# A change to a kernel

A Trainium2 kernel in Tile. Each change is traced through the code before it is run; then its result is given, and at the end why.

## The inputs

From the reference program:

~~~python
D_MODEL = 1024
BATCH = 1
SEQ = 1024
DEPTH = 2
EPS = 1e-6
D_FF = 4 * D_MODEL
N_EVEN = (DEPTH + 1) // 2
N_ODD = DEPTH // 2
CHUNK = 128
BLOCK_Q = 128
REL_BUCKETS = 32
REL_MAX_DIST = 128
N_BIAS_HEADS = 8
SSD_D_INNER = D_MODEL
SSD_HEAD_DIM = 64
SSD_HEADS = SSD_D_INNER // SSD_HEAD_DIM
SSD_GROUPS = 4
SSD_STATE = 128
SSD_CONV = 4
SSD_CONV_CH = SSD_D_INNER + 2 * SSD_GROUPS * SSD_STATE
DIFF_HEADS = N_BIAS_HEADS
DIFF_HEAD_DIM = D_MODEL // (2 * DIFF_HEADS)
DIFF_QK = DIFF_HEADS * 2 * DIFF_HEAD_DIM
DIFF_V = DIFF_HEADS * 2 * DIFF_HEAD_DIM
EVEN_SPLITS = (SSD_D_INNER, SSD_CONV_CH, SSD_HEADS, DIFF_QK, DIFF_QK, DIFF_V)
EVEN_IN = sum(EVEN_SPLITS)
EVEN_MIX = SSD_D_INNER + DIFF_V
RET_HEADS = 4
RET_QK_DIM = 128
RET_V_DIM = 256
ROPE_BASE = 10000.0
SWA_HEADS = N_BIAS_HEADS
SWA_KV_HEADS = 2
SWA_HEAD_DIM = 64
WINDOW = 128
ODD_IN = sum(ODD_SPLITS)
ODD_MIX = RET_HEADS * RET_V_DIM + SWA_HEADS * SWA_HEAD_DIM
_drawn_inputs = setup_inputs
def setup_inputs(seed: int = 0) -> dict:
    key = jax.random.key(seed)
    ks = jax.random.split(key, 24)
    def nrm(k, shape, scale):
        return jax.random.normal(k, shape, jnp.float32) * scale
    dt0 = jnp.exp(jax.random.uniform(ks[11], (N_EVEN, SSD_HEADS), jnp.float32,
                                     minval=math.log(1e-3), maxval=math.log(1e-1)))
    return {
        "x": nrm(ks[0], (BATCH, SEQ, D_MODEL), 1.0),
        "c": nrm(ks[1], (BATCH, D_MODEL), 1.0),
        "rel_bias": nrm(ks[2], (REL_BUCKETS, N_BIAS_HEADS), 0.5),
        "norm_gains": 1.0 + nrm(ks[3], (DEPTH, 4, D_MODEL), 0.05),
        "mod_w": nrm(ks[4], (DEPTH, 2, D_MODEL, 3 * D_MODEL), D_MODEL ** -0.5),
        "mod_b": nrm(ks[5], (DEPTH, 2, 3 * D_MODEL), 0.02),
        "mlp_w1": nrm(ks[6], (DEPTH, D_MODEL, D_FF), D_MODEL ** -0.5),
        "mlp_w2": nrm(ks[7], (DEPTH, D_FF, D_MODEL), D_FF ** -0.5),
        "e_w_in": nrm(ks[8], (N_EVEN, D_MODEL, EVEN_IN), D_MODEL ** -0.5),
        "e_conv_w": nrm(ks[9], (N_EVEN, SSD_CONV, SSD_CONV_CH), SSD_CONV ** -0.5),
        "e_conv_b": nrm(ks[10], (N_EVEN, SSD_CONV_CH), 0.02),
        "e_dt_bias": dt0 + jnp.log(-jnp.expm1(-dt0)),
        "e_A_log": jnp.log(jax.random.uniform(ks[12], (N_EVEN, SSD_HEADS), jnp.float32, minval=1.0, maxval=16.0)),
        "e_D": 1.0 + nrm(ks[13], (N_EVEN, SSD_HEADS), 0.05),
        "e_ssd_norm": 1.0 + nrm(ks[14], (N_EVEN, SSD_D_INNER), 0.05),
        "e_lambda": nrm(ks[15], (N_EVEN, 4, DIFF_HEAD_DIM), 0.1),
        "e_diff_norm": 1.0 + nrm(ks[16], (N_EVEN, 2 * DIFF_HEAD_DIM), 0.05),
        "e_w_out": nrm(ks[17], (N_EVEN, EVEN_MIX, D_MODEL), EVEN_MIX ** -0.5),
        "o_w_in": nrm(ks[18], (N_ODD, D_MODEL, ODD_IN), D_MODEL ** -0.5),
        "o_sinks": nrm(ks[19], (N_ODD, SWA_HEADS), 0.5),
        "o_w_out": nrm(ks[20], (N_ODD, ODD_MIX, D_MODEL), ODD_MIX ** -0.5),
    }
def setup_inputs(seed=0):
    import zlib
    import numpy as np
    out = dict(_drawn_inputs(seed))
    spreads = {}
    factors = {'e_conv_b': 5.84, 'e_D': 8.0, 'o_sinks': 8.0}
    for name, (base, spread) in spreads.items():
        noise = np.random.default_rng([zlib.crc32(name.encode()), seed]).standard_normal(out[name].shape)
        drawn = base * np.exp(spread * noise) if base else spread * noise
        out[name] = jnp.asarray(drawn.astype(out[name].dtype))
    for name, factor in factors.items():
        out[name] = (out[name] * factor).astype(out[name].dtype)
    return out
~~~

## The kernel

This version passes the check below. Parts that the changes do not touch are left out, as marked.

~~~python
import math
from collections import deque
from contextlib import ExitStack
import concourse.bass as bass
import concourse.tile as tile
from concourse import mybir
from concourse._compat import with_exitstack
F32 = mybir.dt.float32
F32R = mybir.dt.float32r
BF16 = mybir.dt.bfloat16
AF = mybir.ActivationFunctionType
ALU = mybir.AluOpType
AX = mybir.AxisListType
PSUM = bass.MemoryType.PSUM
DRAM = bass.MemoryType.DRAM
P = 128
D = 1024
NT = 8
EPS = 1e-6
EARLY = 150
LAM_INIT = 0.8 - 0.6 * math.exp(-0.3 * 0)
@with_exitstack
def trunk(ctx: ExitStack, tc: tile.TileContext, x, c, rel_bias, norm_gains, mod_w, mod_b, mlp_w1, mlp_w2,
          e_w_in, e_conv_w, e_conv_b, e_dt_bias, e_A_log, e_D, e_ssd_norm, e_lambda, e_diff_norm, e_w_out,
          o_w_in, o_sinks, o_w_out, k_mat, k_onehot, k_mask, k_rope, k_ret, out, subs=(0, 1, 2, 3)):
# ... lines 26 to 28 left out
    const = ctx.enter_context(tc.tile_pool(name="const", bufs=1))
    wp = ctx.enter_context(tc.tile_pool(name="wp", bufs=4))
    hp = ctx.enter_context(tc.tile_pool(name="hp", bufs=1))
    pg = ctx.enter_context(tc.tile_pool(name="pg", bufs=2, space=PSUM))
    pw = ctx.enter_context(tc.tile_pool(name="pw", bufs=2, space=PSUM))
    pt = ctx.enter_context(tc.tile_pool(name="pt", bufs=2, space=PSUM))
    dp = ctx.enter_context(tc.tile_pool(name="dp", bufs=1, space=DRAM))
    kmat = const.tile([P, 4, P], F32, name="kmat")
    nc.sync.dma_start(out=kmat, in_=k_mat.rearrange("n p c -> p n c"))
    ident, upper, ones = kmat[:, 0], kmat[:, 1], kmat[:, 3]
    expo = const.tile([P, 1], F32, name="expo")
    nc.gpsimd.memset(expo, -0.5)
    rows = wp.tile([P, 2, P], F32, tag="raw", name="rows", bufs=2)
    nc.gpsimd.memset(rows[:, 1], 0.0)
    cols = const.tile([P, 2, P], F32, name="cols")
    nc.sync.dma_start(out=rows[0:8, 0], in_=c[0].rearrange("(k p) -> k p", p=P))
    for s in range(4):
# ... lines 46 to 48 left out
        nc.sync.dma_start(out=rows[40 + 16 * s:56 + 16 * s, 0],
                          in_=mod_b[l, j, 0:2 * D].rearrange("(k p) -> k p", p=P))
# ... lines 51 to 54 left out
    for i in range(2):
        pc = pt.tile([P, 512], F32, tag="t", name=f"pcols{i}")
        nc.tensor.transpose(pc[:, 0:P], rows[:, i], ident)
        nc.vector.tensor_copy(out=cols[:, i], in_=pc[:, 0:P])
    cact = const.tile([P, 8], F32, name="cact")
    th0 = const.tile([P, 8], F32, name="th0")
    nc.scalar.activation(th0, cols[:, 0, 0:8], AF.Tanh, scale=0.5)
    nc.vector.scalar_tensor_tensor(out=cact, in0=th0, scalar=1.0, in1=cols[:, 0, 0:8], op0=ALU.add, op1=ALU.mult)
    nc.vector.tensor_scalar(out=cact, in0=cact, scalar1=0.5, scalar2=None, op0=ALU.mult)
    stat = ctx.enter_context(tc.tile_pool(name="stat", bufs=4))
# ... lines 65 to 74 left out
    bg_n = [0]
    def bg():
        for _ in range(min(bg_n[0], len(bgq))):
            bgq.popleft()()
    def split_w(shape, src):
        wh = wp.tile(shape, F32R, tag="wh", name="wh")
# ... lines 81 to 85 left out
        raw = wp.tile([P, 8, n], F32, tag="raw", name="raw", bufs=2)
# ... lines 87 to 89 left out
    def load_fm(w, c0, nft):
        res = []
        for f in range(0, nft, 2):
            n = min(2, nft - f) * P
            raw = raw_cols(w, c0 + f * P, n)
            for i in range(n // P):
                res.append(split_w([P, 8, P], raw[:, :, i * P:(i + 1) * P]))
        return res
    def load_group(w, r0):
        res = {}
        raws = []
        for fp in range(2):
            raw = wp.tile([P, 2, D], F32, tag="raw", name="raw", bufs=2)
# ... lines 103 to 110 left out
    gg = const.tile([P, D], F32, name="gg")
# ... lines 112 to 114 left out
    def fin_cols(s, pshift, pscale):
        a = const.tile([P, 8], F32, tag=f"a{s}", name=f"a{s}")
        b = const.tile([P, 8], F32, tag=f"b{s}", name=f"b{s}")
        mb = cols[:, 0, 40 + 16 * s:56 + 16 * s]
        nc.vector.tensor_tensor(out=b, in0=pshift, in1=mb[:, 0:8], op=ALU.add)
        nc.vector.tensor_tensor(out=a, in0=pscale, in1=mb[:, 8:16], op=ALU.add)
        nc.vector.scalar_tensor_tensor(out=a, in0=a, scalar=1.0, in1=cols[:, 0, 8 + 8 * s:16 + 8 * s],
                                       op0=ALU.add, op1=ALU.mult)
        mcol[s] = (a, b)
    def mod_first(boot, s, between):
# ... lines 125 to 128 left out
        mb = cols[:, 0, 40 + 16 * s:56 + 16 * s]
        for cp in range(4):
            ps = pg.tile([P, 512], F32, tag="g", name="pmod")
            for third in range(2):
                c0 = third * D + cp * 256
# ... lines 134 to 143 left out
            c2 = slice(cp * 2, cp * 2 + 2)
            nc.vector.tensor_tensor(out=b[:, c2], in0=ps[:, 0:2], in1=mb[:, cp * 2:cp * 2 + 2], op=ALU.add)
            nc.vector.tensor_tensor(out=a[:, c2], in0=ps[:, 2:4], in1=mb[:, 8 + cp * 2:10 + cp * 2], op=ALU.add)
            nc.vector.scalar_tensor_tensor(out=a[:, c2], in0=a[:, c2], scalar=1.0,
                                           in1=cols[:, 0, 8 + 8 * s + cp * 2:10 + 8 * s + cp * 2],
                                           op0=ALU.add, op1=ALU.mult)
            between(cp)
    def mod_tasks(s, third, fin):
        w, _ = mod_src(s)
        st = {}
        def block(kb):
            def go():
                if kb == 0:
                    st["acc"] = const.tile([P, D], F32, tag="macc", name="macc")
                acc = st["acc"]
                raw = wp.tile([P, 2, D], F32, tag="raw", name="raw", bufs=2)
                nc.sync.dma_start(out=raw, in_=w[kb * 256:(kb + 1) * 256, third * D:(third + 1) * D]
# ... lines 161 to 172 left out
    def gate_tasks(s):
        l, j = s // 2, s % 2
        def fin(acc):
            nc.sync.dma_start(out=gg, in_=mod_b[l, j, 2 * D:3 * D].partition_broadcast(P))
            for cc in range(2):
                sl = slice(cc * 512, (cc + 1) * 512)
                ps = pt.tile([P, 512], F32, tag="t", name="pgate")
                mm(ps, lhsT=ones, rhs=acc[:, sl], start=True, stop=True)
                nc.vector.tensor_tensor(out=gg[:, sl], in0=ps, in1=gg[:, sl], op=ALU.add)
            gp = const.tile([P, D], F32, tag="macc", name="gpost")
# ... lines 183 to 185 left out
    def col_tasks(s):
        st = {}
        def fin_t(which):
            def fin(acc):
                ps = pt.tile([P, 512], F32, tag="t", name="pmc")
# ... lines 191 to 200 left out
    xd = {s: dp.tile([NT, P, D], F32, tag=f"xd{s}", name=f"xd{s}") for s in range(3)}
    class Half:
        pass
    class Ypool:
        def __init__(self, boot=False):
            self.stack = ExitStack()
            self.u = self.stack.enter_context(tc.tile_pool(name="boot" if boot else "up", bufs=17, side="right",
                                                           reuse_waits="tile"))
            self.tmp = self.stack.enter_context(tc.tile_pool(name="tmp", bufs=2, side="right", reuse_waits="tile"))
            self.y = self.stack.enter_context(tc.tile_pool(name="yp", bufs=1, side="right", reuse_waits="tile"))
            self.Y = [None] * NT
        def close(self):
            self.stack.close()
    def pre_norm(yp, t, xsrc):
        junk = yp.tmp.tile([P, D], BF16, tag="junk", name="junk")
        ss = stat.tile([P, 1], F32, tag="ss2", name="ss2")
        nc.scalar.activation(junk, xsrc, AF.Square, accum_out=ss)
        r = rstd_of(ss, D)
        nc.vector.tensor_scalar(out=yp.Y[t], in0=xsrc, scalar1=r, scalar2=None, op0=ALU.mult)
    def post(yp, t, s):
        Y = yp.Y[t]
        junk = yp.tmp.tile([P, D], BF16, tag="junk", name="junk")
        ss = stat.tile([P, 1], F32, tag="ss", name="ss")
        nc.scalar.activation(junk, Y, AF.Square, accum_out=ss)
        r = rstd_of(ss, D)
        xt = yp.tmp.tile([P, D], F32, tag="x", name="xt")
# ... lines 227 to 233 left out
    def new_hT(hf):
        return tuple(hp.tile([P, 8, 512], F32R, tag=f"{n}{hf}", name=f"{n}{hf}") for n in ("hh", "hl"))
    def hT_cols(yp, hf, s, h, ks):
        a, b = mcol[s]
        hh, hl = h
        for k in ks:
            ps = pt.tile([P, 512], F32, tag="t", name="pht")
            for i in range(4):
                nc.tensor.transpose(ps[:, i * P:(i + 1) * P], yp.Y[hf * 4 + i][:, k * P:(k + 1) * P], ident)
# ... lines 243 to 246 left out
    def make_hT(yp, hf, s):
        h = new_hT(hf)
        hT_cols(yp, hf, s, h, range(8))
        return h
    hT = [None, None]
    def fm_unit(blk, hf):
        wh, wl = blk
        hh, hl = hT[hf]
        ps = pg.tile([P, 512], F32, tag="g", name="pg")
        for k in range(8):
            mm(ps, lhsT=wh[:, k], rhs=hh[:, k], start=(k == 0), stop=False)
            mm(ps, lhsT=wh[:, k], rhs=hl[:, k], start=False, stop=False)
            mm(ps, lhsT=wl[:, k], rhs=hh[:, k], start=False, stop=(k == 7))
        return ps
    def out_unit(yp, us, blks, t, cc, first):
        ps = pg.tile([P, 512], F32, tag="g", name="pg")
        tl = slice((t % 4) * P, (t % 4 + 1) * P)
        for f in range(4):
            uh, ul = us[t // 4][f]
# ... lines 266 to 269 left out
        if first and cc == 0 and yp.Y[t] is None:
            yp.Y[t] = yp.y.tile([P, D], F32, tag=f"Y{t}", name=f"Y{t}")
        dst = yp.Y[t][:, cc * 512:(cc + 1) * 512]
        if first:
# ... lines 274 to 276 left out
    def out_group(yp, us, blks, s, first, last):
        if not last:
            for cc in range(2):
                for t in range(NT):
                    out_unit(yp, us, blks, t, cc, first)
        else:
            xs = {}
            for t in range(NT):
                for cc in range(2):
                    out_unit(yp, us, blks, t, cc, first)
# ... lines 287 to 301 left out
    def mlp(yp, s, late):
        l = s // 2
        for ch in range(8):
            bg_n[0] = 1 if ch > 0 else 0
            blks = load_fm(mlp_w1[l], ch * 512, 4)
            us = [[], []]
            for hf in range(2):
                if ch == 0 and hf == 1:
                    late()
                for ft in range(4):
                    ps = fm_unit(blks[ft], hf)
# ... lines 313 to 319 left out
                    us[hf].append((uh, ul))
            gb = load_group(mlp_w2[l], ch * 512)
            if ch == 0:
                yp.Y = [None] * NT
            late = out_group(yp, us, gb, s, ch == 0, ch == 7)
        return late
    def tok_unit(blks, t, n):
        ps = pg.tile([P, 512], F32, tag="g", name="pg")
        hh, hl = hT[t // 4]
        tl = slice((t % 4) * P, (t % 4 + 1) * P)
        for k0, nk, (wh, wl) in blks:
            for i in range(nk):
# ... lines 332 to 336 left out
    def proj_tok(w, c0, n, evac, early=False, ts=range(NT)):
        raw = raw_cols(w, c0, n)
# ... lines 339 to 342 left out
        if early:
            units(range(4))
            return lambda: units(range(4, NT))
        units(ts)
    def proj_fm(w, c0, nft, evac, early=False):
        blks = load_fm(w, c0, nft)
        if early:
            for f, blk in enumerate(blks):
                evac(f, 0, fm_unit(blk, 0))
            def rest():
                for f, blk in enumerate(blks):
                    evac(f, 1, fm_unit(blk, 1))
            return rest
        for f, blk in enumerate(blks):
            for hf in range(2):
                evac(f, hf, fm_unit(blk, hf))
    def silu2(pool, dst, src, n):
# ... lines 360 to 376 stand in the diff
            nc.vector.tensor_tensor(out=ks[oth, m, sl], in0=ps[own, :], in1=ks[own, m, sl].bitcast(F32),
                                    op=ALU.subtract)
    def qk(ps, q, mq, ks, mk, qsl, ksl):
        qh, ql = q
        mm(ps, lhsT=qh[:, mq, qsl], rhs=ks[:, mk, ksl], start=True, stop=False)
        rows_ = slice(mk * 64, mk * 64 + 64)
        mm(ps, lhsT=ql[rows_, qsl], rhs=ks[rows_, mk, ksl], start=False, stop=True)
    def softplus(pool, v):
        n = v.shape[1]
        t = [pool.tile([P, n], F32, tag=f"sp{i}", name=f"sp{i}") for i in range(4)]
        nc.vector.scalar_tensor_tensor(out=t[0], in0=v, scalar=-1.0, in1=v, op0=ALU.mult, op1=ALU.max)
        nc.scalar.activation(t[0], t[0], AF.Exp, scale=-1.0)
        nc.vector.tensor_scalar(out=t[1], in0=t[0], scalar1=2.0, scalar2=None, op0=ALU.add)
        nc.vector.reciprocal(out=t[1], in_=t[1])
        nc.vector.tensor_tensor(out=t[0], in0=t[0], in1=t[1], op=ALU.mult)
        nc.vector.tensor_tensor(out=t[1], in0=t[0], in1=t[0], op=ALU.mult)
        nc.vector.tensor_scalar(out=t[2], in0=t[1], scalar1=1.0 / 17, scalar2=None, op0=ALU.mult)
        for d in (15, 13, 11, 9, 7, 5, 3):
            nc.vector.scalar_tensor_tensor(out=t[2], in0=t[2], scalar=1.0 / d, in1=t[1], op0=ALU.add, op1=ALU.mult)
        nc.vector.scalar_tensor_tensor(out=t[2], in0=t[2], scalar=1.0, in1=t[0], op0=ALU.add, op1=ALU.mult)
# ... lines 397 to 431 stand in the diff
                    nc.scalar.copy(out=uh, in_=ps)
                    nc.vector.tensor_tensor(out=ul, in0=ps, in1=uh.bitcast(F32), op=ALU.subtract)
                else:
                    nc.scalar.activation(uh, ps, AF.Copy, scale=col)
                    nc.vector.scalar_tensor_tensor(out=ul, in0=ps, scalar=col, in1=uh.bitcast(F32),
                                                   op0=ALU.mult, op1=ALU.subtract)
            return dst
        def finish(self):
            yp = Ypool()
# ... lines 441 to 451 stand in the diff
                        out_unit(yp, [None, us], self.gb, t, cc, i == 1)
            n = len(self.order)
            for i in range(2, n):
# ... lines 455 to 461 stand in the diff
    vd = dp.tile([8, P * 384], F32, name="vd")
    def bias_rows(boot):
        rb = boot.tile([32, 8], F32, name="rb", bufs=1)
        nc.sync.dma_start(out=rb, in_=rel_bias)
        rbb = const.tile([32, 8, P], F32, tag="macc", name="rbb")
        nc.vector.tensor_copy(out=rbb, in_=rb.unsqueeze(2).broadcast_to([32, 8, P]))
        one = wp.tile([32, 384], F32, tag="wh", name="onehot")
        nc.sync.dma_start(out=one, in_=k_onehot)
        msk = wp.tile([P, 384], F32, tag="wl", name="msk")
        nc.sync.dma_start(out=msk, in_=k_mask[0, 0:384].partition_broadcast(P))
        v = hp.tile([P, 8, 384], F32, tag="hl1", name="vrows")
# ... lines 473 to 479 left out
    def even_mixer(prev, late):
        bg_n[0] = 0
# ... lines 482 to 484 left out
        yd = [dp.tile([P, 8, 512], F32, tag=f"ye{g}", name=f"ye{g}") for g in range(4)]
        ssq = const.tile([P, 8, 4], F32, name="ssq")
        with ExitStack() as st:
            mp = st.enter_context(tc.tile_pool(name="ssd", bufs=1, side="right", reuse_waits="tile"))
            cw = mp.tile([P, 5, 16], F32, name="cw")
            nc.vector.tensor_scalar(out=cw[:, 0:4], in0=cols[:, 1, 0:64].rearrange("p (i k) -> p i k", i=4),
                                    scalar1=0.5, scalar2=None, op0=ALU.mult)
            nc.vector.tensor_scalar(out=cw[:, 4], in0=cols[:, 0, 104:120], scalar1=0.5, scalar2=None, op0=ALU.mult)
            hv = mp.tile([P, 3, 16], F32, name="hv")
            for i, src in enumerate((e_dt_bias, e_A_log, e_D)):
# ... lines 495 to 503 left out
            def time_steps():
# ... lines 505 to 511 left out
                for lhs, dst in ((upper, ecs), (kmat[:, 2], d2e), (ones, cdec)):
                    ps = pt.tile([P, 512], F32, tag="t", name="pcs")
                    mm(ps[:, 0:P], lhsT=lhs, rhs=dA.rearrange("p c h -> p (c h)"), start=True, stop=True)
                    nc.scalar.activation(dst.rearrange("p c h -> p (c h)"), ps[:, 0:P], AF.Exp)
            def conv_in(c0, early=False):
                xc = mp.tile([P, 3 + D], F32, tag="xc", name="xc", bufs=2)
                nc.gpsimd.memset(xc[:, 0:3], 0.0)
                put = lambda f, hf, ps: nc.scalar.copy(out=xc[:, 3 + hf * 512:515 + hf * 512], in_=ps)
                if not early:
                    return xc, proj_fm(w, c0, 1, put)
                with tc.high_priority(offset=EARLY):
                    return xc, proj_fm(w, c0, 1, put, True)
            conv_b = None
            for g in range(4):
                zs = mp.tile([P, 8, 256], F32, tag="zs", name="zs", bufs=2)
                if g == 0:
                    blks = []
                    for k0, nk in ((0, 3), (3, 3), (6, 2)):
                        raw = wp.tile([P, nk, 272], F32, tag="raw", name="raw", bufs=2)
                        rows_w = w[k0 * P:(k0 + nk) * P]
# ... lines 532 to 534 left out
                        blks.append((k0, nk, split_w([P, nk, 272], raw)))
# ... lines 536 to 540 left out
                    with tc.high_priority(offset=EARLY):
                        z_dt(range(4))
                    conv_b = conv_in(2048, early=True)
                    z_dt(range(4, NT))
# ... lines 545 to 548 left out
                def conv(key, ft, c0, given=None):
                    xc, rest = given or conv_in(c0)
                    if rest:
                        rest()
                    ft_c = ft
                    h = mp.tile([P, D], F32, tag="ch", name="ch", bufs=2)
                    nc.vector.tensor_scalar(out=h, in0=xc[:, 0:D], scalar1=cw[:, 0, ft_c:ft_c + 1],
                                            scalar2=cw[:, 4, ft_c:ft_c + 1], op0=ALU.mult, op1=ALU.add)
                    for i in range(1, 4):
                        nc.vector.scalar_tensor_tensor(out=h, in0=xc[:, i:i + D], scalar=cw[:, i, ft_c:ft_c + 1],
                                                       in1=h, op0=ALU.mult, op1=ALU.add)
                    o = mp.tile([P, D], F32, tag=f"fm{key}", name=f"fm{key}")
# ... lines 561 to 568 left out
                hsl = slice(4 * g, 4 * g + 4)
                for ci in range(NT):
                    sl = slice(ci * P, (ci + 1) * P)
# ... lines 572 to 574 left out
                    for i, (eng, src) in enumerate(((nc.vector, dAh.bitcast(F32)), (nc.gpsimd, dAl))):
# ... lines 576 to 580 left out
                    mm(ps[:, 1, 0:P], lhsT=fm["b"][:, sl], rhs=fm["c"][:, sl], start=True, stop=True)
# ... lines 582 to 586 left out
                    px = pt.tile([P, 512], F32, tag="t", name="pxt")
                    for i, key in enumerate(("x0", "x1", "b")):
                        nc.tensor.transpose(px[:, i * P:(i + 1) * P], fm[key][:, sl], ident)
# ... lines 590 to 599 left out
                    py = pt.tile([P, 512], F32, tag="t", name="py")
# ... lines 601 to 603 left out
                    if ci:
                        mm(py[:, 256:512], lhsT=fm["c"][:, sl], rhs=state, start=True, stop=True)
# ... lines 606 to 613 left out
                    nc.sync.dma_start(out=yd[g // 2][:, ci, (g % 2) * 256:(g % 2) * 256 + 256],
                                      in_=y.rearrange("p r d -> p (r d)"))
                    if ci < NT - 1:
# ... lines 617 to 630 left out
        nc.vector.tensor_scalar(out=ssum, in0=ssum, scalar1=1.0 / D, scalar2=EPS, op0=ALU.mult, op1=ALU.add)
        nc.gpsimd.tensor_tensor(out=rs, in0=ssum, in1=expo.broadcast_to([P, 8]), op=ALU.pow)
        with ExitStack() as st:
            mp = st.enter_context(tc.tile_pool(name="diff", bufs=1, side="right", reuse_waits="tile"))
            dn = const.tile([P, 1], F32, name="dn")
            nc.vector.tensor_scalar(out=dn, in0=cols[:, 1, 64:65], scalar1=1.0 - LAM_INIT, scalar2=None, op0=ALU.mult)
# ... lines 637 to 642 left out
            nc.scalar.activation(lsum, lsum, AF.Exp)
            nlam = mp.tile([P, 1], F32, name="nlam")
            nc.vector.scalar_tensor_tensor(out=nlam, in0=lsum[:, 1:2], scalar=-LAM_INIT, in1=lsum[:, 0:1],
                                           op0=ALU.add, op1=ALU.subtract)
            vs = {}
            def v_half(h):
                if h % 2 == 1 and h < 7 or h == 0:
                    vs[(h + 1) // 2] = mp.tile([P, 8, 256], F32, tag="v", name="v", bufs=2)
                if h < 7:
                    i = (h + 1) // 2
# ... lines 653 to 668 stand in the diff
                    both = pw.tile([P, 2, 512], F32, tag="s", name="psc2") if nk <= 512 else None
                    for m in range(2):
# ... lines 671 to 677 stand in the diff
                                                       op0=ALU.add, op1=ALU.max, accum_out=mx[:, 0:1])
                        if nk > near:
                            nc.vector.reduce_max(out=mx[:, 1:2], in_=ps[:, 0:nk - near], axis=AX.X)
                            nc.vector.tensor_scalar(out=mx[:, 2:3], in0=mx[:, 0:1], scalar1=mx[:, 1:2], scalar2=-1.0,
                                                    op0=ALU.max, op1=ALU.mult)
                        else:
                            nc.vector.tensor_scalar(out=mx[:, 2:3], in0=mx[:, 0:1], scalar1=-1.0, scalar2=None,
                                                    op0=ALU.mult)
                        p = mp.tile([P, D], F32, tag=f"p{m}", name=f"p{m}", bufs=2 - m)
                        nc.scalar.activation(p[:, 0:nk], ps[:, 0:nk], AF.Exp, bias=mx[:, 2:3], accum_out=mx[:, 3:4])
# ... lines 688 to 695 left out
                    nc.vector.scalar_tensor_tensor(out=at[:, 0:nk], in0=prob[1][:, 0:nk], scalar=rc[:, 2:3],
                                                   in1=at[:, 0:nk], op0=ALU.mult, op1=ALU.add)
                    aTs = []
                    for k0 in range(0, qb + 1, 4):
                        n = min(4, qb + 1 - k0)
                        pst = pt.tile([P, 512], F32, tag="t", name="pat")
                        for i in range(n):
                            nc.tensor.transpose(pst[:, i * P:(i + 1) * P], at[:, (k0 + i) * P:(k0 + i + 1) * P], ident)
                        aT = mp.tile([P, 4, P], F32, tag="aT", name="aT", bufs=3)
                        nc.any.tensor_copy(out=aT[:, 0:n], in_=pst[:, 0:n * P].rearrange("p (i q) -> p i q", q=P))
                        aTs.append(aT)
                    po = pt.tile([P, 512], F32, tag="t", name="pav")
                    for kb in range(qb + 1):
                        mm(po[:, 0:P], lhsT=aTs[kb // 4][:, kb % 4], rhs=vs[h // 2][:, kb, (h % 2) * P:(h % 2 + 1) * P],
                           start=(kb == 0), stop=(kb == qb))
                    sq = mp.tile([P, P], BF16, tag="sq", name="sq", bufs=2)
                    ss = stat.tile([P, 1], F32, tag="ssd_", name="ssd_")
                    nc.scalar.activation(sq, po[:, 0:P], AF.Square, scale=rc[:, 0:1], accum_out=ss)
                    r = rstd_of(ss, P, tag="rdiff")
                    nc.vector.tensor_scalar(out=ys[:, qb], in0=po[:, 0:P], scalar1=r, scalar2=rc[:, 0:1],
# ... lines 716 to 722 stand in the diff
        late()
        prev.close()
        w = o_w_in[0]
# ... lines 726 to 738 stand in the diff
            nc.gpsimd.tensor_tensor(out=sw, in0=sw, in1=rope[:, 1, sl], op=ALU.mult)
            nc.vector.tensor_tensor(out=dst[:, sl], in0=dst[:, sl], in1=sw, op=ALU.add)
        rest = []
        def ret_q(pool, h, early=False):
            qT = pool.tile([P, D], F32, tag="qT", name="qT")
            rest.append(proj_fm(w, h * P, 1, lambda f, hf, ps: roped(qT, hf, ps), early))
            return qT
        def ret_k(pool, h, early=False):
            kT = pool.tile([P, D], F32, tag="kT", name="kT")
            rest.append(proj_fm(w, 512 + h * P, 1, lambda f, hf, ps: roped(kT, hf, ps), early))
            return kT
        def ret_v(pool, h, early=False):
            v = pool.tile([P, 8, 256], F32, tag="v", name="v")
            rest.append(proj_tok(w, 1024 + h * 256, 256, lambda t, ps: nc.scalar.copy(out=v[:, t], in_=ps), early))
# ... lines 753 to 762 stand in the diff
            nc.sync.dma_start(out=sk, in_=o_sinks[0].partition_broadcast(P))
            far = mp.tile([P, 8], F32, name="far")
            nc.sync.dma_start(out=far, in_=rel_bias[31].partition_broadcast(P))
            nc.vector.tensor_tensor(out=sk, in0=sk, in1=far, op=ALU.subtract)
            wm = mp.tile([P, 256], F32, name="wm")
            nc.sync.dma_start(out=wm, in_=k_mask[1, 127:127 + P * 383].rearrange("(p n) -> p n", n=383)[:, 0:256])
            ks = [mp.tile([P, 2, D], F32R, name=f"ks{i}") for i in range(2)]
            vT = mp.tile([P, D], F32, name="vT")
            v = mp.tile([P, 8, P], F32, name="vs")
            def k_both(f, hf, ps):
                sl = slice(hf * 512, (hf + 1) * 512)
                half = (slice(0, 64), slice(64, 128))
                for kv in range(2):
                    own = ks[kv][half[kv], kv, sl]
                    nc.scalar.copy(out=own, in_=ps[half[kv], :])
                    nc.scalar.copy(out=ks[kv][half[1 - kv], 1 - kv, sl], in_=ps[half[kv], :])
                    for dst in (ks[kv][half[1 - kv], kv, sl], ks[kv][half[kv], 1 - kv, sl]):
                        nc.vector.tensor_tensor(out=dst, in0=ps[half[kv], :], in1=own.bitcast(F32), op=ALU.subtract)
            proj_fm(w, 3584, 1, k_both)
            proj_fm(w, 3712, 1, lambda f, hf, ps: nc.scalar.copy(out=vT[:, hf * 512:(hf + 1) * 512], in_=ps))
            for c0 in range(0, 8, 4):
                pv = pt.tile([P, 512], F32, tag="t", name="pv")
                for i in range(4):
                    nc.tensor.transpose(pv[:, i * P:(i + 1) * P], vT[:, (c0 + i) * P:(c0 + i + 1) * P], ident)
                nc.vector.tensor_copy(out=v[:, c0:c0 + 4], in_=pv.rearrange("p (c d) -> p c d", d=P))
            for i in range(4):
                kv = i // 2
                bt = mp.tile([P, 2, 256], F32, tag="bt", name="bt", bufs=2)
# ... lines 791 to 798 stand in the diff
                    nk = (b + 1) * P - k0
                    nb = nk // P
                    ps = pw.tile([P, 2, 512], F32, tag="s", name="pswa")
                    mx = stat.tile([P, 4, 2], F32, tag="mxs", name="mxs")
                    pr = mp.tile([P, 2, 256], F32, tag="pr", name="pr", bufs=2)
                    for m in range(2):
                        pm = ps[:, m, 0:nk]
                        qk(pm, q, m, ks[kv], m, slice(b * P, (b + 1) * P), slice(k0, k0 + nk))
                        nc.vector.tensor_tensor_reduce(out=pm, in0=pm, in1=bt[:, m, 256 - nk:256], scale=1.0,
                                                       scalar=-3.0e38, op0=ALU.add, op1=ALU.max,
# ... lines 809 to 811 left out
                    for m in range(2):
                        nc.scalar.activation(pr[:, m, 0:nk], ps[:, m, 0:nk], AF.Exp, bias=mx[:, 1, m:m + 1],
# ... lines 814 to 818 left out
                    pst = pt.tile([P, 512], F32, tag="t", name="pat")
                    for m in range(2):
                        for j in range(nb):
                            c0 = (m * nb + j) * P
                            nc.tensor.transpose(pst[:, c0:c0 + P], pr[:, m, j * P:(j + 1) * P], ident)
                    aT = mp.tile([P, 4, P], F32, tag="aT", name="aT", bufs=2)
                    nc.any.tensor_copy(out=aT[:, 0:2 * nb], in_=pst[:, 0:2 * nb * P].rearrange("p (r q) -> p r q", q=P))
                    po = pt.tile([P, 512], F32, tag="t", name="pav")
                    for m in range(2):
                        for j in range(nb):
                            mm(po[:, m * 64:(m + 1) * 64], lhsT=aT[:, m * nb + j],
                               rhs=v[:, k0 // P + j, kv * 64:kv * 64 + 64], start=(j == 0), stop=(j == nb - 1))
                    ys = mp.tile([P, 2, 64], F32, tag="ys", name="ys", bufs=2)
                    nc.vector.tensor_tensor(out=ys, in0=po[:, 0:P].rearrange("p (r d) -> p r d", r=2),
                                            in1=mx[:, 2].unsqueeze(2).broadcast_to([P, 2, 64]), op=ALU.mult)
# ... lines 834 to 839 stand in the diff
            proj_tok(w, 2048 + h * 256, 256, lambda t, ps: silu2(rb, sg[:, t], ps, 256))
            qx = rb.tile([P, 8, P], F32, tag="qx", name="qx")
            nc.vector.tensor_tensor(out=qx, in0=qT.rearrange("p (c l) -> p c l", l=P),
                                    in1=ret[:, h, P:2 * P].unsqueeze(1).broadcast_to([P, 8, P]), op=ALU.mult)
            kz = rb.tile([P, 8, P], F32, tag="kz", name="kz")
            for c0 in range(0, 8, 4):
                pk = pt.tile([P, 512], F32, tag="t", name="pkz")
                for i in range(4):
                    nc.tensor.transpose(pk[:, i * P:(i + 1) * P], kT[:, (c0 + i) * P:(c0 + i + 1) * P], ident)
                nc.scalar.activation(kz[:, c0:c0 + 4], pk.rearrange("p (c d) -> p c d", d=P), AF.Copy,
                                     scale=ret[:, h, 2 * P:2 * P + 1])
            g128 = math.exp(P * math.log(1.0 - 2.0 ** (-5.0 - h)))
            state = ys = None
            for ci in range(NT):
                sl = slice(ci * P, (ci + 1) * P)
                ps = pw.tile([P, 2, 512], F32, tag="s", name="pret")
                mm(ps[:, 1, 0:P], lhsT=kT[:, sl], rhs=qT[:, sl], start=True, stop=True)
                sc = rb.tile([P, P], F32, tag="sc", name="sc", bufs=2)
                nc.vector.tensor_tensor(out=sc, in0=ps[:, 1, 0:P], in1=ret[:, h, 0:P], op=ALU.mult)
# ... lines 859 to 862 left out
                if ci < NT - 1:
                    kvp = ps[:, 1, 256:512]
                    mm(kvp, lhsT=kz[:, ci], rhs=v[:, ci], start=True, stop=True)
                    new = rb.tile([P, 256], F32, tag="state", name="state", bufs=2)
# ... lines 867 to 872 left out
                sq = rb.tile([P, 256], BF16, tag="sq", name="sq")
                ss = stat.tile([P, 1], F32, tag="ssr", name="ssr")
                nc.scalar.activation(sq, o, AF.Square, accum_out=ss)
                r = rstd_of(ss, 256, tag="rret")
                r2 = stat.tile([P, 1], F32, tag="r2", name="r2")
                nc.vector.tensor_scalar(out=r2, in0=r, scalar1=0.5, scalar2=None, op0=ALU.mult)
                if ci % 2 == 0:
                    ys = rb.tile([P, 2, 256], F32, tag="ys", name="ys", bufs=2)
                nc.vector.scalar_tensor_tensor(out=ys[:, ci % 2], in0=o, scalar=r2, in1=sg[:, ci],
                                               op0=ALU.mult, op1=ALU.mult)
# ... lines 883 to 889 stand in the diff
    yp = Ypool(boot=True)
    def load_x(t):
        yp.Y[t] = yp.y.tile([P, D], F32, tag=f"Y{t}", name=f"Y{t}")
        nc.sync.dma_start(out=yp.Y[t], in_=x[0].rearrange("(t p) d -> t p d", p=P)[t])
        pre_norm(yp, t, yp.Y[t])
    for t in range(4):
        load_x(t)
    vrows = bias_rows(yp.u)
    hT[0] = new_hT(0)
    def between(cp):
# ... lines 900 to 915 left out
def host_consts():
# ... lines 917 to 931 left out
    half = 64
    inv = np.power(np.float32(10000.0), -np.arange(half, dtype=np.float32) / np.float32(half)).astype(np.float32)
    ang = np.arange(D, dtype=np.float32)[None, :] * inv[:, None]
    cos, sin = np.cos(ang), np.sin(ang)
    k_rope = np.stack([np.concatenate([cos, cos]), np.concatenate([-sin, sin])]).astype(np.float32)
    lg = np.log(1.0 - 2.0 ** (-5.0 - np.arange(4)))
    rel = i[None, :] - i[:, None]
    k_ret = np.zeros((4, P, 2 * P + 1), np.float32)
    for h in range(4):
        k_ret[h, :, 0:P] = np.where(rel >= 0, np.exp(np.maximum(rel, 0) * lg[h]), 0) * P ** -0.5
        k_ret[h, :, P:2 * P] = np.exp((i + 1) * lg[h])[None]
        k_ret[h, :, 2 * P] = np.exp((P - 1 - i) * lg[h]) * P ** -0.5
    return {"k_mat": k_mat, "k_onehot": k_onehot, "k_mask": k_mask, "k_rope": k_rope, "k_ret": k_ret}
_INS = ["x", "c", "rel_bias", "norm_gains", "mod_w", "mod_b", "mlp_w1", "mlp_w2", "e_w_in", "e_conv_w", "e_conv_b",
        "e_dt_bias", "e_A_log", "e_D", "e_ssd_norm", "e_lambda", "e_diff_norm", "e_w_out", "o_w_in", "o_sinks",
        "o_w_out"]
_OUTS = [((1, 1024, 1024), "float32")]
def kernel(**inputs):
    import numpy as _np
    import concourse.bacc as _bacc
# ... lines 952 to 958 stand in the diff
    for name, a in given.items():
        arrays[f"in_{name}_dram"] = a
        args.append(nc.dram_tensor(f"in_{name}_dram", a.shape, _mybir.dt.from_np(a.dtype), kind="ExternalInput").ap())
    for i, (shape, dtype) in enumerate(_OUTS):
        dt = _mybir.dt.from_np(_np.dtype(dtype))
        args.append(nc.dram_tensor(f"out_{i}_dram", shape, dt, kind="ExternalOutput").ap())
    with _tile.TileContext(nc, schedule_with_timeline_sim=True) as tc:
        trunk(tc, *args)
    r = _run(nc, [arrays], core_ids=[0])
    return r.results[0]["out_0_dram"]
~~~

## The check

Each version is built for the chip and then run in the instruction-level simulator with its race detector on. The run must end, and the outputs must be finite and agree with the reference within bounds. A version can fail by a data race, a semaphore race, a deadlock, NaN or inf, wrong values, a read of memory that it has not written, or a refusal by the build. The simulator fills memory that was never written with NaN and refuses most reads of bytes that still belong to an earlier tile. Tile gives a tile its slot at its first write; tiles of one tag take their slots in the order in which the code first writes them, while other ready work may be reordered; a deadlock over slots is found when the kernel is built.

## Change 1, to the kernel above

~~~diff
--- before.py
+++ after.py
@@ -360,17 +360,15 @@
         th = pool.tile([P, n], F32, tag="th", name="th", bufs=2)
         nc.scalar.activation(th, src, AF.Tanh, scale=0.5)
         nc.vector.scalar_tensor_tensor(out=dst, in0=th, scalar=1.0, in1=src, op0=ALU.add, op1=ALU.mult)
-    def q_stack(q, hf, ps):
+    def q_stack(q, sl, ps):
         qh, ql = q
-        sl = slice(hf * 512, (hf + 1) * 512)
         for m in range(2):
             own, oth = slice(m * 64, m * 64 + 64), slice(64 - m * 64, 128 - m * 64)
             nc.scalar.activation(qh[own, m, sl], ps[own, :], AF.Copy, scale=0.125)
             nc.scalar.activation(qh[oth, m, sl], ps[own, :], AF.Copy, scale=0.125)
             nc.vector.scalar_tensor_tensor(out=ql[own, sl], in0=ps[own, :], scalar=0.125,
                                            in1=qh[own, m, sl].bitcast(F32), op0=ALU.mult, op1=ALU.subtract)
-    def k_stack(ks, hf, ps):
-        sl = slice(hf * 512, (hf + 1) * 512)
+    def k_stack(ks, sl, ps):
         for m in range(2):
             own, oth = slice(m * 64, m * 64 + 64), slice(64 - m * 64, 128 - m * 64)
             nc.scalar.copy(out=ks[own, m, sl], in_=ps[own, :])
@@ -397,35 +395,33 @@
         nc.vector.tensor_scalar(out=t[3], in0=v, scalar1=0.0, scalar2=None, op0=ALU.max)
         nc.vector.scalar_tensor_tensor(out=v, in0=t[2], scalar=2.0, in1=t[3], op0=ALU.mult, op1=ALU.add)
     class MixerOut:
-        def __init__(self, s, w, yd, order, row_scale, colscale):
+        def __init__(self, s, w, yd, order, row_scale, colscale, room):
             self.s, self.w, self.yd, self.order = s, w, yd, order
             self.row_scale, self.colscale = row_scale, colscale
             self.y03 = hp.tile([P, 4, D], F32, tag="hh1", name="y03")
             self.Y = [self.y03[:, t] for t in range(4)]
-            yr = self.load("hh0", (0, 1), 0)
             for i, tag in enumerate(("hl1", "hl0")):
+                if i or room is None:
+                    room = hp.tile([P, 8, 512], F32, tag="hh0", name="yr")[:, 0:4]
+                nc.sync.dma_start(out=room, in_=yd[order[i]][:, 0:4])
+                yr = [room[:, t] for t in range(4)]
                 u = hp.tile([P, 8, 512], F32R, tag=tag, name="u03")
-                us = self.half(i, 0, yr[:, i], [(u[:, 2 * f], u[:, 2 * f + 1]) for f in range(4)], pg, "g")
+                us = self.half(i, 0, yr, [(u[:, 2 * f], u[:, 2 * f + 1]) for f in range(4)], pg, "g")
                 self.gb = load_group(w, order[i] * 512)
                 for cc in range(2):
                     for t in range(4):
                         out_unit(self, [us, None], self.gb, t, cc, i == 0)
-        def load(self, tag, groups, hf):
-            yr = hp.tile([P, 2, 4, 512], F32, tag=tag, name="yr")
-            for n, i in enumerate(groups):
-                nc.sync.dma_start(out=yr[:, n], in_=self.yd[self.order[i]][:, hf * 4:hf * 4 + 4])
-            return yr
         def half(self, i, hf, yr, dst, pool, tag):
             g = self.order[i]
             if self.row_scale(g) is not None:
                 for t in range(4):
-                    nc.vector.tensor_scalar(out=yr[:, t], in0=yr[:, t],
+                    nc.vector.tensor_scalar(out=yr[t], in0=yr[t],
                                             scalar1=self.row_scale(g)[:, hf * 4 + t:hf * 4 + t + 1],
                                             scalar2=None, op0=ALU.mult)
             for f in range(4):
                 ps = pool.tile([P, 512], F32, tag=tag, name="pyt")
                 for j in range(4):
-                    nc.tensor.transpose(ps[:, j * P:(j + 1) * P], yr[:, j, f * P:(f + 1) * P], ident)
+                    nc.tensor.transpose(ps[:, j * P:(j + 1) * P], yr[j][:, f * P:(f + 1) * P], ident)
                 uh, ul = dst[f]
                 col = self.colscale(g, f)
                 if col is None:
@@ -441,11 +437,12 @@
             yp.Y[0:4] = self.Y
             def u_tiles():
                 return [tuple(yp.u.tile([P, 512], F32R, tag="u", name="u") for _ in range(2)) for _ in range(4)]
-            yr = self.load("hl1", (0, 1), 1)
+            yr = hp.tile([P, 2, 4, 512], F32, tag="hl1", name="yr")
             for i in (1, 0):
-                us = self.half(i, 1, yr[:, i], u_tiles(), pt, "t")
+                nc.sync.dma_start(out=yr[:, i], in_=self.yd[self.order[i]][:, 4:8])
+                us = self.half(i, 1, [yr[:, i, t] for t in range(4)], u_tiles(), pt, "t")
                 if i == 0:
-                    bg_n[0] = 5
+                    bg_n[0] = 2
                     self.gb = load_group(self.w, self.order[0] * 512)
                 for cc in range(2):
                     for t in range(4, 8):
@@ -455,7 +452,7 @@
                 bg_n[0] = 5
                 yr = hp.tile([P, 8, 512], F32, tag=("hh0", "hl0")[i % 2], name="yr")
                 nc.sync.dma_start(out=yr, in_=self.yd[self.order[i]])
-                us = [self.half(i, hf, yr[:, hf * 4:hf * 4 + 4], u_tiles(), pt, "t") for hf in range(2)]
+                us = [self.half(i, hf, [yr[:, hf * 4 + t] for t in range(4)], u_tiles(), pt, "t") for hf in range(2)]
                 gb = load_group(self.w, self.order[i] * 512)
                 late = out_group(yp, us, gb, self.s, False, i == n - 1)
             return yp, late
@@ -653,16 +650,19 @@
                     proj_tok(w, 5136 + i * 256, 256, lambda t, ps: nc.scalar.copy(out=vs[i][:, t], in_=ps),
                              ts=range(8) if h == 0 else range(4) if h % 2 else range(4, 8))
             for h in range(8):
-                q = (mp.tile([P, 2, D], F32R, tag="qh", name="qh", bufs=2),
-                     mp.tile([P, D], F32R, tag="ql", name="ql", bufs=2))
-                ks = mp.tile([P, 2, D], F32R, tag="ks", name="ks", bufs=2)
-                proj_fm(w, 3088 + h * P, 1, lambda f, hf, ps: q_stack(q, hf, ps))
+                q = [(mp.tile([P, 2, 512], F32R, tag=f"qh{i}", name=f"qh{i}", bufs=3 - i),
+                      mp.tile([P, 512], F32R, tag=f"ql{i}", name=f"ql{i}", bufs=3 - i)) for i in range(2)]
+                ks = [mp.tile([P, 2, 512], F32R, tag=f"ks{i}", name=f"ks{i}", bufs=3 - i) for i in range(2)]
+                wq, wk = load_fm(w, 3088 + h * P, 1)[0], load_fm(w, 4112 + h * P, 1)[0]
+                q_stack(q[1], slice(0, 512), fm_unit(wq, 1))
+                k_stack(ks[1], slice(0, 512), fm_unit(wk, 1))
                 v_half(h)
-                proj_fm(w, 4112 + h * P, 1, lambda f, hf, ps: k_stack(ks, hf, ps))
+                k_stack(ks[0], slice(0, 512), fm_unit(wk, 0))
+                q_stack(q[0], slice(0, 512), fm_unit(wq, 0))
                 bt = mp.tile([P, 256], F32, tag="bt", name="bt", bufs=2)
                 bias_tile(bt, h)
                 ys = mp.tile([P, 8, P], F32, tag="ys", name="ys")
-                for qb in range(NT):
+                for qb in reversed(range(NT)):
                     nk = (qb + 1) * P
                     near = min(nk, 256)
                     prob, sums = [], []
@@ -671,7 +671,8 @@
                         ps = both[:, m] if nk <= 512 else pw.tile([P, D], F32, tag="s", name="psc")
                         for n0 in range(0, nk, 512):
                             n1 = min(n0 + 512, nk)
-                            qk(ps[:, n0:n1], q, m, ks, m, slice(qb * P, nk), slice(n0, n1))
+                            qk(ps[:, n0:n1], q[qb // 4], m, ks[n0 // 512], m,
+                               slice(qb % 4 * P, qb % 4 * P + P), slice(0, n1 - n0))
                         mx = stat.tile([P, 4], F32, tag="mx", name="mx")
                         nc.vector.tensor_tensor_reduce(out=ps[:, nk - near:nk], in0=ps[:, nk - near:nk],
                                                        in1=bt[:, 256 - near:256], scale=1.0, scalar=-3.0e38,
@@ -716,7 +717,8 @@
                                             op0=ALU.mult, op1=ALU.mult)
                 nc.sync.dma_start(out=yd[2 + h // 4][:, :, (h % 4) * P:(h % 4 + 1) * P], in_=ys)
             mo = MixerOut(0, e_w_out[0], yd, (0, 1, 2, 3), lambda g: rs if g < 2 else None,
-                          lambda g, f: cols[:, 0, 120 + g * 4 + f:121 + g * 4 + f] if g < 2 else dn)
+                          lambda g, f: cols[:, 0, 120 + g * 4 + f:121 + g * 4 + f] if g < 2 else dn,
+                          mp.tile([P, 8, 256], F32, tag="v", name="yr", bufs=2).rearrange("p (n t) d -> p n (t d)", n=4))
         return mo.finish()
     def odd_mixer(prev, late):
         bg_n[0] = 0
@@ -726,13 +728,15 @@
         yd = [dp.tile([P, 8, 512], F32, tag=f"yo{g}", name=f"yo{g}") for g in range(3)]
         outer = ExitStack()
         ra = outer.enter_context(tc.tile_pool(name="reta", bufs=1, side="right", reuse_waits="tile"))
-        rope = ra.tile([P, 2, D], F32, name="rope")
-        nc.sync.dma_start(out=rope, in_=k_rope.rearrange("i p t -> p i t"))
-        ret = ra.tile([P, 4, 2 * P + 1], F32, name="ret")
-        nc.sync.dma_start(out=ret, in_=k_ret.rearrange("h p n -> p h n"))
+        tab = {}
+        def rope_pool(pool):
+            tab["pool"] = pool
+            tab["rope"] = pool.tile([P, 2, D], F32, name="rope")
+            nc.sync.dma_start(out=tab["rope"], in_=k_rope.rearrange("i p t -> p i t"))
         def roped(dst, hf, ps):
+            rope = tab["rope"]
             sl = slice(hf * 512, (hf + 1) * 512)
-            sw = ra.tile([P, 512], F32, tag="sw", name="sw", bufs=2)
+            sw = tab["pool"].tile([P, 512], F32, tag="sw", name="sw", bufs=2)
             nc.scalar.copy(out=sw[0:64], in_=ps[64:128, :])
             nc.scalar.copy(out=sw[64:128], in_=ps[0:64, :])
             nc.vector.tensor_tensor(out=dst[:, sl], in0=ps, in1=rope[:, 0, sl], op=ALU.mult)
@@ -753,10 +757,12 @@
             return v
         def ret_proj(pool, h, early=False):
             return ret_q(pool, h, early), ret_k(pool, h, early), ret_v(pool, h, early)
-        with tc.high_priority(offset=EARLY):
-            first = ret_proj(ra, 0, True)
-        for f in rest:
-            f()
+        with tc.tile_pool(name="rope0", bufs=1, side="right", reuse_waits="tile") as pool:
+            rope_pool(pool)
+            with tc.high_priority(offset=EARLY):
+                first = ret_proj(ra, 0, True)
+            for f in rest:
+                f()
         with ExitStack() as st:
             mp = st.enter_context(tc.tile_pool(name="swa", bufs=1, side="right", reuse_waits="tile"))
             sk = mp.tile([P, 8], F32, name="sink")
@@ -791,8 +797,9 @@
                 for m in range(2):
                     bias_tile(bt[:, m], 2 * i + m)
                 nc.gpsimd.tensor_tensor(out=bt, in0=bt, in1=wm.unsqueeze(1).broadcast_to([P, 2, 256]), op=ALU.add)
-                q = (mp.tile([P, 2, D], F32R, tag="qh", name="qh"), mp.tile([P, D], F32R, tag="ql", name="ql"))
-                proj_fm(w, 3072 + i * P, 1, lambda f, hf, ps: q_stack(q, hf, ps))
+                q = (mp.tile([P, 2, D], F32R, tag="qh", name="qh", bufs=2),
+                     mp.tile([P, D], F32R, tag="ql", name="ql", bufs=2))
+                proj_fm(w, 3072 + i * P, 1, lambda f, hf, ps: q_stack(q, slice(hf * 512, (hf + 1) * 512), ps))
                 sks = sk[:, 2 * i:2 * i + 2]
                 for b in range(NT):
                     k0 = max(b - 1, 0) * P
@@ -834,6 +841,9 @@
                     nc.sync.dma_start(out=yd[2][:, b, i * P:(i + 1) * P], in_=ys.rearrange("p r d -> p (r d)"))
         rb = outer.enter_context(tc.tile_pool(name="retb", bufs=1, side="right", reuse_waits="tile"))
         bg_n[0] = 1
+        ret = rb.tile([P, 4, 2 * P + 1], F32, name="ret")
+        nc.sync.dma_start(out=ret, in_=k_ret.rearrange("h p n -> p h n"))
+        rope_pool(rb)
         for h in range(4):
             qT, kT, v = first if h == 0 else ret_proj((ra, rb)[h % 2], h)
             sg = rb.tile([P, 8, 256], F32, tag="sg", name="sg", bufs=2)
@@ -883,7 +893,8 @@
                 if ci % 2:
                     nc.sync.dma_start(out=yd[h // 2][:, ci - 1:ci + 1, (h % 2) * 256:(h % 2) * 256 + 256], in_=ys)
         bg_n[0] = 0
-        mo = MixerOut(2, o_w_out[0], yd, (2, 0, 1), lambda g: None, lambda g, f: None)
+        mo = MixerOut(2, o_w_out[0], yd, (2, 0, 1), lambda g: None, lambda g, f: None,
+                      None)
         outer.close()
         return mo.finish()
     s0 = subs[0]
@@ -952,7 +963,7 @@
     import concourse.tile as _tile
     from concourse import mybir as _mybir
     from concourse.bass_utils import run_bass_kernel_spmd as _run
-    nc = _bacc.Bacc("TRN2", target_bir_lowering=False, num_devices=1)
+    nc = _bacc.Bacc("TRN2", target_bir_lowering=False, num_devices=1, dynamic_dma_scratch_size=1024)
     arrays, args = {}, []
     given = {name: _np.ascontiguousarray(inputs[name]) for name in _INS}
     given.update(host_consts())
~~~

### Trace

1. The hunks, in diff order.
- `q_stack` and `k_stack` take a slice `sl` instead of `hf`.
- `MixerOut.__init__` gains `room`. `load` goes, and each group loads four [P,512] rows, from `room` or from tag `hh0`. `half` takes a list `yr[t]`.
- `finish` fills `yr` (tag `hl1`) per group. `bg_n` becomes 2 instead of 5 there, and later groups pass lists.
- The diff heads split `q` and `ks` into halves with tags `qh0/qh1`, `ql0/ql1`, `ks0/ks1` (bufs 3 and 2). `load_fm` is called twice before four `fm_unit` calls, and `qb` runs in reverse. `qk` indexes the halves.
- Even `MixerOut` gets a tile of tag `v` as `room`; odd gets None.
- `rope` and `sw` move to pool `rope0`, then to `retb`. `ret` moves to `retb`. SWA `qh`, `ql` get bufs=2.
- `dynamic_dma_scratch_size=1024`.

2. Callers of the changed signatures. `q_stack` is called in the diff heads with `slice(0, 512)` on [P,2,512] and [P,512] tiles, and in SWA with `slice(hf * 512, (hf + 1) * 512)` on [P,2,D]. `k_stack` is called only in the diff heads, because SWA uses `k_both`. The PSUM source is [P,512] each time, so shapes agree. Engines and partition halves are as before. Closed.

3. Do the `qk` indices cover the same scores? For qb=7, nk=1024: n0=0 uses `ks[0]` 0:512 and n0=512 uses `ks[1]` 0:512; q is `q[1]` at columns 384:512, token 512+384=896=7·128. For qb=4, nk=640: the second piece is `ks[1]` 0:128, with `q[1]` 0:128. For qb=3, nk=512: one piece, `ks[0]` 0:512, with `q[0]` 384:512. For qb=0, nk=128: `ks[0]` 0:128, `q[0]` 0:128. Inside `qk`, `qh[:, mq, qsl]` and `ql[rows_, qsl]` match the new ranks. Each matmul output lies in one 2 KiB bank of the pw tile, with start on the first matmul and stop on the second. Index mapping is right.

4. Does reversing `qb` expose unwritten bytes? `p[:, 0:nk]` is written by the activation before use; transposes read `at` up to (qb+1)·128 = nk; `aT[:, 0:n]` is written for exactly the n blocks read. The last group for qb=4 has n=1 and reads `kb % 4` = 0. `ys[:, qb]` gets all eight indices before its one store DMA. All of `vs[h // 2]` needs to be written for qb=7 at once: h=0 writes range(8) of vs[0]; h=1 writes t 0-3 of vs[1], and h=2 writes 4-7 of vs[1] inside `v_half(2)`, before any PV matmul of h=2. h=6 completes vs[3] likewise. Lines 688 to 695 are left out, but the softmax there is per `qb`. Closed by `v_half(h)` standing before the loop.

5. Can the weight slots form a cycle? `wq` and `wk` hold two `wh` and two `wl` slots out of four. `v_half` then calls `proj_tok`, and `fm_unit(wk, 0)` and `fm_unit(wq, 0)` come after it. If `proj_tok` took three blocks, the third would wait for `wq` or `wk`, whose last readers take `pg` tiles after the v tiles: a cycle. The block count is in left-out lines 339 to 342. What is printed: `split_w([P, 8, P]` uses 4096 B per partition, the g==0 case with 272 columns uses nk=3,3,2 (3264 B). For 256 columns, four k rows are exactly 4096 B, so two blocks fit that slot size. Two plus two equals four, which fits. The dependence on unseen lines remains a risk, not a finding.

6. `raw` with bufs=2: the `wq` raw is consumed by its own split, then the `wk` raw, then the v raw. None waits on a matmul beyond the split's slots. `pg` has two slots and each unit is evacuated immediately, by `q_stack`, `k_stack` or, in `v_half`, `nc.scalar.copy`. The halves' slots: at head h+1, `qh1` takes its second slot; at h+2 it waits for head h's qb 7..4 reads, which precede in code. `ks1` likewise. `ks0` and `qh0` have three. No later write is needed for those releases.

7. `room` in the even mixer. `v` tiles are vs[0] (h=0), vs[1] (h=1), vs[2] (h=3), vs[3] (h=5), with bufs=2. The fifth takes vs[2]'s slot, last read at h=5, and vs[3] stays for h=7. The rearrangement `p (n t) d -> p n (t d)` with n=4 makes [P,4,512] over contiguous 8·256 values. The DMA from `yd[order[i]][:, 0:4]` has shape [P,4,512]. It writes all elements before `half` scales `yr[t]` and transposes it. The tile lives in pool `diff`, still open during `MixerOut`. Closed by the constructor call standing inside the `with` block.

8. `hh0` turnover. Even i=1 takes `hh0` after hT[0]'s last readers, `fm_unit(wk, 0)` and `fm_unit(wq, 0)` of h=7, earlier in code. Odd i=0 and i=1 both take `hh0` with bufs=1: i=1's DMA needs only the i=0 transposes done, and those write `pg` tiles evacuated to `u` (`hl1`). y03 sits in `hh1`, and u for i=1 in `hl0`. No circular hold. `finish` takes `hl1` after the i=0 out_units read u; the i=2 load takes `hh0` after i=1's transposes, and i=3 takes `hl0` after i=1's u is read. All forward.

9. `finish` ordering. i=1 uses `self.gb` left from the constructor's last trip (order[1]) with first True for t=4..7, then i=0 loads `order[0]`. `yr[:, 1]` is filled, scaled, transposed, then `yr[:, 0]`. `yr[:, i, t]` is [P,512], the operand `half` expects. The row scale columns use hf*4+t with hf=1. Correct.

10. `bg_n` 5 to 2: could the gate tasks be missing before `post`? A `mod_tasks` run covers 1024 rows in blocks of 256, four blocks, the gate's among them. Where `bg()` is called is left out. Even with one call per `load_group`, even has 2+5+5 = 12 before the last group's units. Odd has `bg_n[0] = 1` through the retention projections (1+4·3 = 13 column loads) plus 2+5. The gate's share fits if it is queued first; that order is not printed. No failure shown.

11. Rope tables. `rope_pool(pool)` loads rope before `ret_proj(ra, 0, True)`, and every deferred `rest` closure runs inside the `with`. Heads 1 to 3 use `rope_pool(rb)`, called before the loop. `first` lives in `ra`, not in `rope0`. `ret` is read only within the loop after its DMA. Pools nest `reta`, `rope0` closed, `swa` closed, `retb`. Closed.

12. Space, in KiB. Diff pool: q and k halves were 40, now 12+8+6+4+12+8 = 50, growth 10. SWA grows 12 but loses rope 8, sw 4, ret 4. Retention holds the same tables as before. The Trainium skill's SBUF page gives about 208 usable after a 16 KiB descriptor scratch; a 1 KiB scratch gives 15 back, more than 10. That scratch serves SWDGE, and every DMA printed is on `nc.sync`, HWDGE, which by the DMA page has no SBUF ring. Rough sum for diff: const about 13, wp 48, hp 64, diff about 91, total near 216 against 223. Fits.

13. Weighing. No fault follows from the printed lines. The riskiest new access is the `wh`/`wl` hold of `wq` and `wk` across `v_half`, closed by four slots against two plus two 4096-byte blocks; next is `room` in the `v` slot, closed by vs[2]'s last use at h=5. The forecast is that the version passes, with residual risk of a slot deadlock or a space refusal.

Verdict before the run: it passes the check (chance of passing: 84 in 100).

### Result

The version passed the check.

## Why change 1 passed

A near version deadlocked:

~~~text
DeadlockException: Deadlock detected!
Tile yr_19859 (needed by I-19862, InstDMACopy from kernel.py::408) is waiting for a slot of tag 'hh0' of pool 'hp' (bufs=1); all of that tag's slots are held by yr_19858.
Tile pyt_19878 (needed by I-19879, InstMatmult from kernel.py::426) is waiting for a slot of tag 'g' of pool 'pg' (bufs=2); all of that tag's slots are held by pyt_19864, pyt_19871.
Tile raw_20390 (needed by I-20391, InstDMACopy from kernel.py::103) is waiting for a slot of tag 'raw' (without tag= or offset=, a tile's tag is its name) of pool 'wp' (bufs=2); all of that tag's slots are held by raw_20056, raw_20058.
[cut]
~~~

From that version to this one (the hunks that bear on the fault; 3 others are left out):

~~~diff
--- before.py
+++ after.py
@@ -402,10 +402,8 @@
             self.Y = [self.y03[:, t] for t in range(4)]
             for i, tag in enumerate(("hl1", "hl0")):
-                if i:
-                    yr = hp.tile([P, 8, 512], F32, tag="hh0", name="yr")
-                    room = [yr[:, 2 * n:2 * n + 2] for n in range(2)]
-                for n in range(2):
-                    nc.sync.dma_start(out=room[n], in_=yd[order[i]][:, 2 * n:2 * n + 2])
-                yr = [room[t // 2][:, t % 2] for t in range(4)]
+                if i or room is None:
+                    room = hp.tile([P, 8, 512], F32, tag="hh0", name="yr")[:, 0:4]
+                nc.sync.dma_start(out=room, in_=yd[order[i]][:, 0:4])
+                yr = [room[:, t] for t in range(4)]
                 u = hp.tile([P, 8, 512], F32R, tag=tag, name="u03")
                 us = self.half(i, 0, yr, [(u[:, 2 * f], u[:, 2 * f + 1]) for f in range(4)], pg, "g")
@@ -897,5 +895,5 @@
         bg_n[0] = 0
         mo = MixerOut(2, o_w_out[0], yd, (2, 0, 1), lambda g: None, lambda g, f: None,
-                      [hp.tile([P, 8, 512], F32, tag="hh0", name="yr")[:, 2 * i:2 * i + 2] for i in range(2)])
+                      None)
         outer.close()
         return mo.finish()
~~~

The easiest place to break is the `hh0` staging of `MixerOut` in the odd mixer. Tag `hh0` of `hp` has one slot. The odd call passes `None`, so each of the two trips runs `room = hp.tile([P, 8, 512], F32, tag="hh0", name="yr")[:, 0:4]`, one tile filled by one DMA. All four rows of a trip lie in that tile, and its last readers are that trip's transposes. The second trip's tile waits only for work earlier in the code.

The near version built its rooms with `for i in range(2)` around that same `hp.tile(...)` call, giving two `hh0` tiles alive together. Each `pyt` tile takes transposes for j = 0 to 3, so it needs `room[0]` for t = 0, 1 and `room[1]` for t = 2, 3. The message shows it: `yr_19859` waits while `yr_19858` holds the only slot. The first cannot be released before transposes that need the second. The wait of `pyt_19878` is part of the ring: the two `pg` slots are held by `pyt_19864` and `pyt_19871`, whose transposes for j = 2 and 3 need `room[1]`, while the later `pyt` tiles still have to read `room[0]` before `yr_19858` is released. The wait of `raw_20390` likely follows from that; the message does not state the link.

The rule comes from the message and the stated slot rule: tiles needed together must not exceed their tag's slots. The build finds this deadlock, so nothing reaches a chip.

The trace in hindsight. The forecast was right. Step 8 decides it: it takes both odd `hh0` tiles in turn and notes that the second needs "only the i=0 transposes done". Step 5 rested on left-out lines: the block count in `proj_tok` was inferred from 4096 B. Step 10 rested on the unseen call sites of `bg()`, and step 12 on an estimated total and on how the builder uses the scratch argument. The pass settles that this build finds no slot cycle and no lack of space, and that the outputs agree; it does not confirm the inferred counts. Step 13 ranks the weight slots as the riskiest place, whereas the near run failed at `hh0`.

To carry over. When a staging buffer is split into several tiles of one tag, count how many are needed together by one consumer, here four transposes into one PSUM tile, and compare that with the tag's `bufs`.
